# A change to a kernel

A Trainium2 kernel in raw Bass. Each change is traced through the code before it is run; then its result is given, and at the end why.

## The inputs

From the reference program:

~~~python
D_MODEL = 1024
BATCH = 1
SEQ = 512
DEPTH = 1
N_HEADS_A = 8
HEAD_DIM = 64
WIDTH_A = N_HEADS_A * HEAD_DIM
IDX_HEADS = 8
IDX_DIM = 64
TOPK_MAX = 256
N_HEADS_B = 8
WIDTH_B = N_HEADS_B * HEAD_DIM
N_BUCKETS = 32
MAX_DISTANCE = 128
PEER_HEADS = 8
N_KEYS = 128
N_EXPERTS = N_KEYS * N_KEYS
PEER_QDIM = 256
PEER_HALF = PEER_QDIM // 2
PEER_TOPK = 16
Q_BLOCK = 128
TOK_CHUNK = 128
EPS = 1e-6
IN_SPLIT_SIZES = (WIDTH_A, WIDTH_A, WIDTH_A,
                  IDX_HEADS * IDX_DIM, IDX_DIM, IDX_HEADS,
                  WIDTH_B, WIDTH_B, WIDTH_B,
                  D_MODEL, D_MODEL)
IN_WIDTH = 3 * WIDTH_A + IDX_HEADS * IDX_DIM + IDX_DIM + IDX_HEADS + 3 * WIDTH_B + 2 * D_MODEL
CHUNK = 64
N_META = 16
D_MIX = D_MODEL
D_ATTN = D_MIX // 2
N_HEADS = D_ATTN // HEAD_DIM
D_POOL = D_MIX - D_ATTN
POOL_WINDOWS = (2, 4, 8, 16)
N_POOL_GROUPS = len(POOL_WINDOWS)
POOL_GROUP_DIM = D_POOL // N_POOL_GROUPS
D_IN = 3 * D_ATTN + N_HEADS + D_POOL
def setup_inputs(seed=0):
    out = dict(first_inputs(seed))
    for name, value in second_inputs(seed + 1).items():
        if name != "x":
            out[name + "_2"] = value
    return out
def setup_inputs(seed=0):
    import zlib
    import numpy as np
    out = dict(_drawn_inputs(seed))
    spreads = {}
    factors = {'b_ada': 5.187,
     'norm1_g': 4.415,
     'norm2_g': 3.623,
     'rel_bias': 3.854,
     'q_norm_w_2': 6.209,
     'k_norm_w_2': 8.0}
    for name, (base, spread) in spreads.items():
        noise = np.random.default_rng([zlib.crc32(name.encode()), seed]).standard_normal(out[name].shape)
        drawn = base * np.exp(spread * noise) if base else spread * noise
        out[name] = __import__('jax').numpy.asarray(drawn.astype(out[name].dtype))
    for name, factor in factors.items():
        out[name] = (out[name] * factor).astype(out[name].dtype)
    return out
~~~

## The kernel

This version passes the check below. Parts that the changes do not touch are left out, as marked.

~~~python
import concourse.bass as bass
from concourse import mybir
from contextlib import ExitStack, contextmanager
P = 128
D = 1024
KT = D // P
T = 512
TT = T // P
META = 16
L2 = META + T
NH, DH = 8, 64
HP = NH // 2
TOPK = 128
BUCKETS = 32
REL = T + P - 1
PH, NK, PK = 8, 128, 16
ADA = 6 * D // P
# ... lines 18 to 21 left out
HIGHS = 2
SLOT = 8
ADA_SLOTS, ADA_FIRST = 6, 16
ADA_ORDER = [*range(8, 16), *range(8), *range(16, ADA)]
HEADS = TT * PH
FIRST, EARLY, LEAD = 1, 5, 6
PARTS, BEST_PART = 12, 7
# ... lines 29 to 35 stand in the diff
B_IN, B_V, B_POOL, B_OUT, B_UP, B_DOWN, BLOCK = 0, 12, 16, 17, 25, 69, 93
GROUPS = [(512 * g, min(512, FF * P - 512 * g)) for g in range(-(-FF * P // 512))]
UPS, DOWNS = 2 * FF, FF
LAST = FIRST_BLOCK + BLOCK + B_UP
TILES = FIRST_BLOCK + BLOCK + UPS + DOWNS
RING_TILES = LAST + UPS + DOWNS
V_QK, V_KI, V_WI, V_PROJ, V_OUT = 0, 20, 21, 22, 30
# ... lines 43 to 50 left out
LAST_ORDER = (0, 4, 12, 13, 14, 15, 1, 5, 2, 6, 3, 7, 8, 9, 10, 11, 16)
IN_ORDER = [tuple(range(12)), tuple(m for m in LAST_ORDER if m < 12)]
# ... lines 53 to 57 left out
def choose_plan():
    todo = [(c, p) for c in range(FIRST, HEADS) for p in range(PARTS)]
    at = [[] for _ in range(HEADS * PK)]
    for n in range(HEADS * PK):
        if n < PARTS // 2:
            at[n] += [todo.pop(0), todo.pop(0)]
        elif todo and (n // PK >= EARLY or n % PK < PARTS or n < PK + PARTS // 2):
            at[n].append(todo.pop(0))
    assert not todo
    return at
# ... lines 68 to 142 left out
def last_tiles():
    order = []
    for j, (_, width) in enumerate(GROUPS):
        per = D // width
        for up in range(2):
            order += [("gate up".split()[up], j, at, per) for at in range(KT // per)]
    return order + [("down", c, at, 2) for c in range(2) for at in range(FF // 2)]
LAST_TILES = last_tiles()
def last_tile(name, j, at=None):
    return max(i for i, t in enumerate(LAST_TILES) if t[0] == name and t[1] == j and at in (None, t[2]))
# ... lines 153 to 164 left out
        self.sem = sem
    def ready(self, n):
        return n + 1 + self.CREDIT
# ... lines 168 to 171 left out
        self.eng, self.sem, self.n, self.shift = eng, sem, 0, 0
# ... lines 173 to 185 left out
def program(nc, xT, metaT, cond, w_ada, small, onehot, rel_bias, w_stream, sub_keys, experts, outT, last_out):
# ... lines 187 to 191 left out
    with ctx:
        def sb(name, shape, dtype=f32):
            return ctx.enter_context(nc.sbuf_tensor(name, shape, dtype))
        place = {}
        def sb_placed(name, shape, dtype=f32):
            place[name] = -(-nc.sbuf_base // 32) * 32
            return sb(name, shape, dtype)
        def over(name, shape, other, dtype=f32r, start=0):
            return nc.alloc_sbuf_tensor_at(name, shape, dtype, offset=place[other] + 4 * start)
# ... lines 201 to 206 left out
        ring = sb_placed("ring", [P, SLOTS, D])
        ring_low = over("ring_low", [P, SLOTS, D], "ring")
        w_high = sb_placed("w_high", [P, HIGHS, D], f32r)
        vec = sb("vec", [P, SMALL])
        mod = sb("mod", [P, ADA])
# ... lines 212 to 242 left out
        def inside(a, at, *shape):
# ... lines 244 to 246 left out
            a = a[:, at:at + n]
# ... lines 248 to 252 left out
        qk = take(20, T)
        QI, KA, QA, KB, QB = 0, 4, 8, 12, 16
        ki = take(T)
# ... lines 256 to 258 left out
        gates = take(16, T)
# ... lines 260 to 262 left out
        logit = [sq[:, 0, 0:T], sq[:, 1, 0:T], take(T), take(T)]
        wi_rows = sq[0:NH, 0, 0:T]
        work = used[0]
        bias_rows = take(NH, T)
        y_low = [over("ya_low", [P, HP, T], "arena", start=work), over("yb_low", [P, HP, T], "arena", start=KB * T)]
        used[0] = work
        rel_row = take(2 * T)[0:NH, 0:REL]
        onehot_sb = take(1024)[0:BUCKETS, 0:REL]
        used[0] = 0
        y_high = [take_rounded("ya_high", HP, T), over("yb_high", [P, HP, T], "arena", start=QB * T)]
        merged_high = take_rounded("merged_high", KT, T)
        merged_low = over("merged_low", [P, KT, T], "arena", start=gates_at)
        used[0] = gates_at
        ada = take(ADA_SLOTS, D)
        v_high = take_rounded("v_high", 2, D)
        cvec = inside(arena, masks_at, D)
        used[0] = gates_at
        later = [None, inside(arena, used[0], 2, 2 * P), inside(arena, used[0] + 4 * P, 2, P)]
        relu = [take(T) for _ in range(2)]
        score = [None] + [take(P * (i + 1)) for i in range(1, TT)]
        az = [take(2, T - P * i) for i in range(TT)]
        early = {i: [None, None] for i in (3, 2)}
        for c in range(2):
            early[3][c], early[2][c] = take(2, P), take(2, 2 * P)
            assert c or used[0] <= gates_at + ADA_SLOTS * D
        late = {i: take(2, T - P * i) for i in (1, 0)}
        assert used[0] <= gates_at + 16 * T
# ... lines 290 to 294 left out
        h_tok = take(TT, D)
        rows_at = used[0]
        rows = take(SLOT, 2 * D)
        small_at = used[0]
        used[0] = h_tok_at + D
        keys = take(16, NK)
        qh = [take(T) for _ in range(2)]
        used[0] = small_at
        spare = over("spare", [P, 2 * D], "hn_high", f32)
        acc = spare[:].rearrange("p (a b) -> p a b", b=D)
# ... lines 305 to 329 left out
        tail_of_hn = nc.alloc_sbuf_tensor_at("hn_rest", [P, KT * L2 - 2 * D], f32, offset=place["hn_high"] + 8 * D)
        w_rest = nc.alloc_sbuf_tensor_at("w_rest", [P, 2 * D], f32, offset=place["w_high"])
# ... lines 332 to 335 left out
        v2_low = inside(arena, 8 * L2, 3, T)
        logs = inside(arena, 8 * L2 + 3 * T, WIDE[0])
        v2_late = inside(arena, h_tok_at, 2, T)
        square2 = inside(arena, h_tok_at + 2 * T, 3, WIDE[0])
# ... lines 340 to 353 left out
        last_high = over("last_high", [P, SLOTS, D], "arena", start=0)
# ... lines 355 to 360 left out
        assert 2 * (FF + KT) * PAIR + 1024 <= SLOT * 2 * D
        silu_rows = inside(tail_of_hn, 0, 2, 512)
        x_rows = inside(arena, h_tok_at, 2, D)
        out_rows = inside(arena, h_tok_at + 2 * D, 4, 512)
        psum = ctx.enter_context(nc.psum_tensor("psum", [P, 8 * 512], f32))
        def bank(b, width=512, start=0):
            return psum[:, b * 512 + start:b * 512 + start + width]
# ... lines 368 to 371 left out
        def wait_full(eng, g, *name):
            if g and name[0] in ("in", "v", "pool"):
                at = LAST_ORDER.index({"in": IN_ORDER[1][name[1]], "v": B_V + 3, "pool": B_POOL}[name[0]])
                eng.wait_ge(tile_done.sem, tile_done.ready(FIRST_BLOCK + BLOCK + at))
# ... lines 376 to 388 left out
        def z_both(step):
            i = TT - 1 - step % TT
            return psum[:, z_bank(step) * 512:(z_bank(step) + 2) * 512].rearrange("p (e c) -> p e c", e=2)[:, :, 0:T - P * i]
# ... lines 392 to 394 left out
        x_loaded, vec_loaded, meta_loaded, cond_loaded = (sem(n) for n in (
            "x_loaded", "vec_loaded", "meta_loaded", "cond_loaded"))
        onehot_loaded, rel_stored, bias_loaded, keys_loaded = (sem(n) for n in (
            "onehot_loaded", "rel_stored", "bias_loaded", "keys_loaded"))
        ada_ready = [sem(f"ada_ready{i}") for i in range(ADA_SLOTS)]
        rows_ready = [sem(f"rows_ready{i}") for i in range(SLOT)]
        out_stored = [sem(f"out_stored{a}") for a in range(2)]
        consts_done = sem("consts_done")
        cum_stored, cum_loaded = sem("cum_stored"), sem("cum_loaded")
        signals = {"pe": [], "act": [], "dve": [], "pool": []}
        def signal(engine, name):
            s = Signal(sem(name))
            signals[engine].append(s)
            return s
# ... lines 409 to 414 stand in the diff
        high_ready = signal("act", "high_ready")
        sq_ready = signal("act", "sq_ready")
        sq_used = signal("pe", "sq_used")
        root_ready = signal("act", "root_ready")
        hn_ready = signal("dve", "hn_ready")
        dense_dve = signal("dve", "dense_dve")
        dense_act = signal("act", "dense_act")
# ... lines 422 to 513 left out
        def _(sp_eng):
            eng = sp_eng
            def ada_load(n):
                if n >= ADA_SLOTS:
                    eng.wait_ge(ada_used.sem, ada_used.ready(n - ADA_SLOTS))
                eng.dma_start(ada[:, n % ADA_SLOTS, :], w_ada[ADA_ORDER[n]]).then_inc(ada_ready[n % ADA_SLOTS], 16)
# ... lines 520 to 530 left out
            eng.dma_start(cvec[:], cond.to_broadcast([P, D])).then_inc(cond_loaded, 16)
# ... lines 532 to 544 left out
            for n in range(ADA_FIRST, ADA_FIRST + ADA_SLOTS):
                ada_load(n)
            for m in range(FIRST_BLOCK - SLOTS - FIRST_BLOCK % SLOTS):
                refill(m + SLOTS)
                for n in range(ADA_FIRST + ADA_SLOTS + 2 * m, min(ADA_FIRST + ADA_SLOTS + 2 * m + 2, ADA)):
# ... lines 550 to 568 left out
        def _(pe):
            mm = nc.tensor.matmul
# ... lines 571 to 576 left out
            def part(a, *index):
                return tuple(half[index] for half in a)
            def product(out, a, b, start, stop):
                mm(out, a[0], b[0], start=start, stop=False)
                mm(out, a[0], b[1], start=False, stop=False)
                return mm(out, a[1], b[0], start=False, stop=stop)
            def mean_square(c, k):
                pe.wait_ge(sq_ready.sem, sq_ready.ready(SQ0[c] + k))
                mm(bank(3), mean_ones[:], sq[:, k % 2, META:], start=k == 0, stop=k == KT - 1)\
# ... lines 586 to 613 left out
            hn_parts = (hn_high, hn_low)
            pe.wait_ge(consts_done, 1)
            pe.wait_ge(onehot_loaded, 32)
            for a in range(2):
                w = min(512, REL - a * 512)
                last = mm(bank(4 + a, w)[0:NH, :], rel_sb[:], onehot_sb[:, a * 512:a * 512 + w], start=True, stop=True)
# ... lines 620 to 625 stand in the diff
                w = tile(S_QK, m)
                pe.wait_ge(dense_dve.sem, dense_dve.free(m, 2))
                dense(bank(m % 2), w, rhs).then_inc(tile_done.sem, 1)
            with pe.Fori(0, 4) as q:
                for j in range(4):
                    w = tile(S_QK + 4, j, q, 4)
# ... lines 632 to 639 left out
            def index_product(n):
# ... lines 641 to 643 left out
                mm(bank(4 + n % 2, P * (i + 1)), qk[r, QI + h // 2, i * P:(i + 1) * P],
# ... lines 645 to 661 left out
            for c in range(TT):
                last = mm(bank(6, NH, c * NH), wi_rows[:, c * P:(c + 1) * P], ident[0:NH, 0:NH], start=True, stop=True)
# ... lines 664 to 666 left out
            def z_product(out, q, e, i, start, stop):
                r = slice(64 * e, 64 * e + 64)
                return mm(out, qk[r, KB + q, i * P:(i + 1) * P], qk[r, QB + q, i * P:T], start=start, stop=stop)
            def z_pair(step):
# ... lines 671 to 673 left out
                for e in range(2):
                    z_product(bank(z_bank(step) + e, T - i * P), p, e, i, True, True).then_inc(z_done.sem, 1)
            def sums(step):
                p, i = step // TT, TT - 1 - step % TT
                pe.wait_ge(sp_gated.sem, sp_gated.ready(step))
                out = [bank(u_bank(step, e), T - i * P) for e in range(2)]
# ... lines 680 to 685 left out
                for e in range(2):
                    last = mm(out[e], neg_tri[:], sp_of(p, i)[:, e, :], start=False, stop=i == TT - 1)
                    if i < TT - 1:
                        last = mm(out[e][:, P:2 * P], neg_ones[:], sp_of(p, i + 1)[:, e, 0:P], start=False, stop=i == 2)
                    if i < 2:
                        last = mm(out[e][:, 2 * P:], neg_ones[:], later[i + 1][:, e, :], start=False, stop=True)
                    last.then_inc(u_done.sem, 1)
            def weighted(step):
# ... lines 694 to 697 left out
                for first, last in ((0, P), (P, T - i * P))[:1 + (i < TT - 1)]:
                    for e in range(2):
                        m = 2 * p + e
                        ins = mm(bank(7, last - first, i * P + first)[64 * e:64 * e + 64, :],
                                 v[:, i, (NH + m) * DH:(NH + m + 1) * DH], az[i][:, e, first:last],
                                 start=i == TT - 1, stop=i == 0 and first > 0)
                        if last == T - i * P:
# ... lines 705 to 718 left out
            def scores(s):
                q, i = s // TT, s % TT
                pe.wait_ge(s_taken.sem, s_taken.free(2 * s + 1, 2))
                for e in range(2):
                    r = slice(64 * e, 64 * e + 64)
                    mm(bank(2 + e, P * (i + 1)), qk[r, QA + q, i * P:(i + 1) * P], qk[r, KA + q, 0:P * (i + 1)],
# ... lines 725 to 740 left out
            def values(s):
# ... lines 742 to 745 left out
                for j in range(i + 1):
                    for e in range(2):
                        h = 2 * q + e
                        last = mm(bank(6 + q % 2, P, i * P)[64 * e:64 * e + 64, :], v[:, j, h * DH:(h + 1) * DH],
# ... lines 750 to 802 left out
            def key_scores(j, q=0, per=0):
                pe.wait_ge(dense_act.sem, dense_act.ready(A_WQ + q * per + j))
                pe.wait_ge(key_taken.sem, key_taken.free(q * per + j, 2))
                for i in range(TT):
                    last = mm(bank(2 + j % 2, P, i * P), qh[j % 2][:, i * P:(i + 1) * P],
                              keys[:, q * per + j, :], start=True, stop=True)
                last.then_inc(key_done.sem, 1)
            def token_rows(n):
# ... lines 811 to 814 left out
                for k in range(KT):
                    out = bank(6 if n == 0 else 2, P, k * P)
                    mm(out, hn_high[:, k, tokens], ident_r[:], start=True, stop=False)
                    last = mm(out, hn_low[:, k, tokens], ident_r[:], start=False, stop=True)
# ... lines 819 to 830 left out
            def combine(n):
# ... lines 832 to 834 left out
                for odd in range(2):
                    s = (n + odd) % SLOT
                    pe.wait_ge(diag_done.sem, diag_done.ready(n + odd))
                    for a in range(2):
                        for t in range(4):
                            k = slice(QUART * t, QUART * t + QUART)
                            b = t ^ (2 * odd + a)
                            last = mm(bank(4 + 2 * odd + a)[QUART * b:QUART * b + QUART, :], diag[k, s, :],
                                      rows[k, s, D + a * 512:D + (a + 1) * 512], start=c == 0, stop=c == P - 2)
                        if a == 1:
                            last.then_inc(rows_used.sem, 1)
            def turn(j, part_of):
# ... lines 847 to 855 left out
                for c in range(4):
                    own_k = slice((4 * part_of + c) * P, (4 * part_of + c + 1) * P)
                    mm(bank(0, P, c * P), acc[:, 0, own_k], own[0], start=True, stop=False)
                    last = mm(bank(0, P, c * P), acc[:, 1, own_k], own[1], start=False, stop=True)
                last.then_inc(f_done.sem, 1)
            def block2(g):
# ... lines 862 to 942 left out
                def in_product(r, ks):
                    w = stationary(B_IN + LAST_ORDER.index(IN_ORDER[1][r]))
                    b = taken("in", r) if 0 in ks else bank_of(g, "in", r)
                    for k in ks:
                        if r == 0:
                            pe.wait_ge(nt_ready.sem, nt_ready.ready(2 * g * KT + k))
                        last = mm(bank(b, wide), w[:, k, :], n_t[:, k, 0:wide], start=k == 0, stop=k == KT - 1)
                    if KT - 1 in ks:
                        last.then_inc(tile_done.sem, 1)
                def square_sum(r):
                    c = taken("square", r)
                    pe.wait_ge(square2_ready.sem, square2_ready.ready(g * 8 + r))
                    mm(bank(c, wide), half_ones[:], square2[:, r % 3, 0:wide], start=True, stop=True)\
                        .then_inc(bank_full[c], 1)
                def forget_gates():
                    b = taken("forget")
                    for k in range(KT):
                        last = mm(bank(b, wide)[0:NH, :], vec[:, B_FG + k * NH:B_FG + (k + 1) * NH], n_t[:, k, 0:wide],
                                  start=k == 0, stop=k == KT - 1)
                    last.then_inc(bank_full[b], 1)
                def value_rows(t, at):
                    w = weights(at).rearrange("p (k m) -> p k m", m=T)
                    for c in range(2):
                        if t == 0:
                            taken("v", c)
                        for k in range(2):
                            last = mm(bank(bank_of(g, "v", c)), n_t[:, 2 * t + k, meta + c * P:meta + (c + 1) * P],
                                      w[:, k, :], start=t + k == 0, stop=t + k == 4)
                    last.then_inc(tile_done.sem, 1)
                def pool_products():
                    w = stationary(B_POOL)
                    for c in range(4):
# ... lines 975 to 977 left out
                        last = mm(bank(b, PAIR, c % 2 * PAIR), w[:, c, :], pooled[g][:, c, :], start=True, stop=True)
                    last.then_inc(tile_done.sem, 1)
                for m in range(12 if g == 0 else 0):
# ... lines 981 to 983 left out
                    for k in range(KT):
                        if k == 4:
                            yield from ticks.until(T_IN + 2 * m + 1)
                        if k == 4 and 3 <= m < 11:
                            c = taken("square", m - 3)
                            pe.wait_ge(square2_ready.sem, square2_ready.ready(g * 8 + m - 3))
                            mm(bank(c, wide), half_ones[:], square2[:, (m - 3) % 3, 0:wide], start=True, stop=True)\
# ... lines 991 to 993 left out
                        last = mm(bank(b, wide), w[:, k, :], n_t[:, k, 0:wide], start=k == 0, stop=k == KT - 1)
# ... lines 995 to 998 left out
                for t in range(4 if g == 0 else 0):
                    for c in range(3):
                        yield from ticks.until(T_V + 3 * t + c)
                        if c == 0:
                            w = weights(B_V + t).rearrange("p (k m) -> p k m", m=T)
# ... lines 1004 to 1007 left out
                        for k in range(2):
                            last = mm(bank(b)[0:META if c == 2 else P, :], n_t[:, 2 * t + k, rows_of], w[:, k, :],
# ... lines 1010 to 1015 left out
                def scores(u):
# ... lines 1017 to 1026 left out
                    for at, upto in (((512, keys_to),) if keys_to > 512 else ()) + ((0, min(keys_to, 512)),):
                        out = bank(b, upto - at, at)
                        mm(out, q2[r, h // 2, q_tokens], k2[r, h // 2, at:upto], start=True, stop=False)
                        if g == 0:
                            mm(out, neg_pick[0:NH, h:h + 1].to_broadcast([NH, P]), cum[0:NH, at:upto],
                               start=False, stop=False)
                        from_mask = max(at, first_mask)
                        last = mm(bank(b, upto - from_mask, from_mask), ident[:],
                                  masked[g][:, from_mask - first_mask:upto - first_mask], start=False, stop=True)
                        last.then_inc(bank_full[b + (at == 512)], 1)
# ... lines 1037 to 1049 left out
                def values(u):
# ... lines 1051 to 1060 left out
                    mm(out, v_meta[0:META, own_h], prob_t[u % 2][0:META, 4, :], start=True, stop=False)
                    for j in range(i + 1):
                        last = mm(out, v2[j][:, own_h], prob_t[u % 2][:, j, :], start=False, stop=j == i)
# ... lines 1064 to 1100 left out
                for m in range(KT):
# ... lines 1102 to 1106 left out
                    for k in range(KT):
                        if k == 4:
                            yield from ticks.until(T_O + 2 * m + 1)
                        last = mm(bank(b, PAIR), w[:, k, :], mix[:, k, :], start=k == 0, stop=k == KT - 1)
# ... lines 1111 to 1121 left out
                for t in range(2 * FF):
# ... lines 1123 to 1125 left out
                    for k in range(KT):
# ... lines 1127 to 1130 left out
                        last = mm(bank(b, PAIR), w[:, k, :], n_t[:, k, 0:PAIR], start=k == 0, stop=k == KT - 1)
                    last.then_inc(tile_done.sem, 1)
                for m in range(KT):
                    b = bank_of(g, "down", m)
                    for f in range(FF):
# ... lines 1136 to 1143 left out
                        last = mm(bank(b, PAIR), w[:, f % 8, :], act_ff[f], start=f == 0, stop=f == FF - 1)
# ... lines 1145 to 1170 left out
        def _(act):
            op = nc.scalar.activation
            start(act, "act")
            steps = Steps(act, own["act"])
            def hold():
                act.sem_inc(held["act"], 1)
            act.dma_start(vec[:], small).then_inc(vec_loaded, 16)
            act.dma_start(rel_sb[:], rel_bias).then_inc(onehot_loaded, 16)
# ... lines 1179 to 1184 stand in the diff
                if same >= 0 and not S_V + 2 <= n < S_V + 4 and not S_WQ + 2 <= n < S_WQ + 4:
                    act.wait_ge(tile_done.sem, tile_done.ready(same))
                op(rounded(n), ring[:, n % SLOTS, :], ACT.Copy).then_inc(w_rounded.sem, 1)
            def high_parts(c, first, shift=None):
                for k in range(KT):
                    act.wait_ge(normed.sem, normed.ready(c * KT + k))
                    if shift is None:
# ... lines 1192 to 1213 left out
            high_parts(0, META, mod[:, 0:KT])
# ... lines 1215 to 1252 left out
            def weights(step, e):
                i = TT - 1 - step % TT
                act.wait_ge(u_masked.sem, u_masked.ready(2 * step + e))
                op(az[i][:, e, :], bank(u_bank(step, e), T - i * P), ACT.Exp).then_inc(a_done.sem, 1)
# ... lines 1257 to 1303 left out
            for m in (0, 8, 4, 12):
                op(gates[:, m:m + 4, :], gates[:, m:m + 4, :], ACT.Sigmoid).then_inc(gates_done.sem, 1)
                if m != 0:
                    high(S_PROJ + 2 + (8, 4, 12).index(m))
# ... lines 1308 to 1310 left out
            high_parts(1, META, mod[:, 24:32])
# ... lines 1312 to 1365 left out
            def sum_out(j):
                act.wait_ge(rows_used.sem, rows_used.ready(j * P + P - 1))
                act.wait_ge(f_done.sem, f_done.free(j, 1))
                op(acc[:], psum[:, 4 * 512:8 * 512].rearrange("p (a b) -> p a b", b=D), ACT.Copy)\
                    .then_inc(acc_done.sem, 1)
            def block2(g):
# ... lines 1372 to 1383 left out
                def last_rows():
# ... lines 1385 to 1387 left out
                    for i in range(len(LAST_TILES)):
# ... lines 1389 to 1392 left out
                        for j, (_, width) in enumerate(GROUPS):
                            if i == last_tile("gate", j) + 1:
                                act.wait_ge(tile_done.sem, tile_done.ready(LAST + i - 1))
                                for t in range(2):
                                    if j:
                                        act.wait_ge(act_done.sem, act_done.ready(2 * j - 2 + t))
                                    op(silu_rows[:, t, 0:width], bank(t, width), ACT.Silu).then_inc(silu_done.sem, 1)
# ... lines 1400 to 1471 left out
                def take_pool(c):
                    b = full("pool", c // 2)
                    ins = op(mix[:, 4 + c, :], bank(b, PAIR, c % 2 * PAIR), ACT.Copy, scale=vec[:, PS + c:PS + c + 1])
# ... lines 1475 to 1542 left out
                if g:
# ... lines 1544 to 1552 left out
                    for u in range(19):
# ... lines 1554 to 1558 left out
                        for r in range(3, 12):
                            if LAST_DENSE.index((r, 1)) // 2 == u:
# ... lines 1561 to 1594 left out
                for f in range(FF):
# ... lines 1596 to 1599 left out
                    steps(op(silu[:, f % 2, :], bank(b, PAIR), ACT.Silu))
# ... lines 1601 to 1632 left out
        def _(pool):
# ... lines 1634 to 1636 left out
            for a, value in ((ident, 0.0), (ones, 1.0), (neg_ones, -1.0), (neg_tri, -1.0),
                             (half_ones, 0.0), (mean_ones, 1.0 / D), (eps, EPS), (causal, 0.0), (strict, 0.0)):
# ... lines 1639 to 1660 left out
            nc.gpsimd.dma_start(bias_rows, bass.AP(tensor=rel_dram.tensor, offset=rel_dram.offset,
                                                 ap=[[1, P], [REL + 1, NH], [1, T]])).then_inc(bias_loaded, 16)
# ... lines 1663 to 1672 left out
            def gather(n):
# ... lines 1674 to 1680 left out
                nc.gpsimd.indirect_dma_start(
                    rows[:, s, :], None, experts,
                    bass.IndirectOffsetOnAxis(ap=eidx[:, n // P % 2, n % P:n % P + 1], axis=0)).then_inc(rows_ready[s], 16)
# ... lines 1684 to 1691 left out
        def _(dve):
# ... lines 1693 to 1698 left out
                steps.wait()
                hold()
            def stt(out, a, s, b, op0, op1):
                return V.scalar_tensor_tensor(out=out, in0=a, scalar=s, in1=b, op0=op0, op1=op1)
            def ttr(out, a, b, op0, op1, accum):
                return V.tensor_tensor_reduce(out=out, in0=a, in1=b, scale=1.0,
                                              scalar=0.0 if op1 == ALU.add else -TAKEN,
# ... lines 1706 to 1713 stand in the diff
                steps(V.tensor_tensor(mod[:, first:last], mod[:, first:last], vec[:, B_ADA + first:B_ADA + last], ALU.add))
            def low(n):
                dve.wait_ge(w_rounded.sem, w_rounded.ready(n))
                V.tensor_tensor(ring_low[:, n % SLOTS, :], ring[:, n % SLOTS, :], rounded(n).bitcast(f32), ALU.subtract)\
                    .then_inc(w_split.sem, 1)
            def root(c):
                dve.wait_ge(root_ready.sem, root_ready.ready(MS[c]))
            dve.wait_ge(cond_done.sem, cond_done.ready(0))
            for n in range(KT):
                ada_tile(n)
            dve.wait_ge(vec_loaded, 16)
            dve.wait_ge(ada_used.sem, ada_used.ready(KT - 1))
            steps(V.tensor_tensor(mod[:, 8:16], mod[:, 8:16], vec[:, B_ADA + 8:B_ADA + 16], ALU.add))
            ada_tile(KT)
            steps.wait()
            steps(stt(gain1[:], mod[:, 8:16], 1.0, vec[:, G1:G1 + KT], ALU.add, ALU.mult))
            def norm(c, first, gain, parts, shift=None, dst=hn):
                if c:
                    root(c)
                for k in range(KT + 2):
# ... lines 1734 to 1736 left out
                    if k >= 2:
                        c = k - 2
                        dve.wait_ge(high_ready.sem, high_ready.ready(parts * KT + c))
                        high = hn_high[:, c, first:].bitcast(f32)
                        stt(hn_low[:, c, first:], hn[:, c, first:], shift[:, c:c + 1], high,
                            ALU.add, ALU.subtract).then_inc(hn_ready.sem, 1)
            def low_part(low, raw, high):
                steps(V.tensor_copy(high, raw))
                steps.wait()
# ... lines 1746 to 1755 stand in the diff
                    low(k - 1)
                if k >= 2:
                    c = k - 2
                    dve.wait_ge(high_ready.sem, high_ready.ready(c))
                    stt(hn_low[:, c, META:], hn[:, c, META:], mod[:, c:c + 1], hn_high[:, c, META:].bitcast(f32),
                        ALU.add, ALU.subtract).then_inc(hn_ready.sem, 1)
# ... lines 1762 to 1769 left out
            for m in range(20):
# ... lines 1771 to 1776 left out
                for n in range(ADA_FIRST + 2 * m, min(ADA_FIRST + 2 * m + 2, ADA)):
                    ada_tile(n)
            ada_bias(ADA_FIRST, ADA)
# ... lines 1780 to 1786 left out
            steps(stt(gain2[:], mod[:, 32:40], 1.0, vec[:, G2:G2 + KT], ALU.add, ALU.mult))
# ... lines 1788 to 1791 left out
            def masks():
                for i in range(1, TT):
# ... lines 1794 to 1797 left out
                    steps(V.tensor_tensor(score[i][:, w - P:w], score[i][:, w - P:w], causal[:], ALU.add))
# ... lines 1799 to 1807 left out
            def add_head(n):
# ... lines 1809 to 1813 left out
                else:
                    dve.wait_ge(relu_used.sem, relu_used.ready(n - 1))
                    ins = stt(score[i], relu[n % 2][:, 0:w], wi[:, i, h:h + 1], score[i], ALU.mult, ALU.add)
# ... lines 1817 to 1833 left out
            def softplus(step):
# ... lines 1835 to 1839 left out
                stt(sp_of(p, i), z_both(step), 0.0, az[i], ALU.max, ALU.add).then_inc(sp_done.sem, 1)
# ... lines 1841 to 1848 left out
            def add_later(step):
# ... lines 1850 to 1852 left out
                if i == 2:
                    steps(V.tensor_tensor(later[2], sp_of(p, 2)[:, :, P:], sp_of(p, 3), ALU.add))
                else:
                    own_sp = sp_of(p, 1)
                    steps(V.tensor_tensor(later[1][:, :, 0:P], own_sp[:, :, P:2 * P], sp_of(p, 2)[:, :, 0:P], ALU.add))
                    steps(V.tensor_tensor(later[1][:, :, P:], own_sp[:, :, 2 * P:], later[2], ALU.add))
                tell(dve, steps, later_ready)
            def mask_out(step, e):
                dve.wait_ge(u_done.sem, u_done.ready(2 * step + e))
                u = bank(u_bank(step, e), P)
                V.tensor_tensor(u, u, strict[:], ALU.add).then_inc(u_masked.sem, 1)
# ... lines 1864 to 1879 left out
            for s in range(-1, S + 1):
# ... lines 1881 to 1884 left out
                for n in (2 * s + 2, 2 * s + 3) if s + 1 < S else ():
# ... lines 1886 to 1889 left out
                    steps(V.tensor_tensor(lg, bank(2 + n % 2, w), bias_rows[:, 2 * q + n % 2, 0:w][:, ::-1], ALU.add))
                    steps.wait()
                    V.tensor_tensor_reduce(out=lg, in0=lg, in1=mask[i], scale=1.0, scalar=-TAKEN, op0=ALU.add,
# ... lines 1893 to 1900 left out
            for q in range(2):
                for j in range(4):
# ... lines 1903 to 1909 left out
                    steps(V.tensor_tensor(gates[:, m, :], gates[:, m, :], gates[:, m + 8, :], ALU.add))
# ... lines 1911 to 1914 left out
            for m in range(KT):
                dve.wait_ge(tile_done.sem, tile_done.ready(S_OUT + m))
                stt(x[:, m, META:], bank(OUT_BANK[m % 2]), mod[:, 16 + m:17 + m], x[:, m, META:], ALU.mult, ALU.add)\
                    .then_inc(dense_dve.sem, 1)
                low(S_OUT + m + 2)
            norm(1, META, gain2, 1, mod[:, 24:32])
            def bc(a, dims, axis):
                return a.unsqueeze(axis).to_broadcast(dims)
            def choose(n):
# ... lines 1924 to 1946 left out
                steps(V.tensor_tensor(cand[:], bc(top[:, 0, :], [P, PK, PK], 2), bc(top[:, 1, :], [P, PK, PK], 1), ALU.add))
# ... lines 1948 to 1979 left out
                steps(V.tensor_reduce(epart[:], hots, AX, ALU.add))
                steps.wait()
                steps(stt(eidx[:, j % 2, h * PK:(h + 1) * PK], epart[:, 0, :], float(NK), epart[:, 1, :], ALU.mult, ALU.add))
# ... lines 1983 to 1990 left out
            def dots(n):
# ... lines 1992 to 1994 left out
                ttr(u, u, h_tok[:, n // P, :], ALU.mult, ALU.add, pre[:, s:s + 1]).then_inc(pre_done.sem, 1)
# ... lines 1996 to 2003 left out
            def block2(g):
# ... lines 2005 to 2021 left out
                def last_rows():
# ... lines 2023 to 2032 left out
                    for i in range(len(LAST_TILES) + 1):
# ... lines 2034 to 2051 left out
                        for c in range(2):
                            if i == last_tile("down", c) + 1:
# ... lines 2054 to 2056 left out
                                for t in range(2):
                                    V.tensor_tensor(out_rows[:, 2 * c + t, :], bank(6 + t if c == 0 else t),
                                                    x_rows[:, t, c * 512:(c + 1) * 512], ALU.add).then_inc(o_ready.sem, 1)
                        last_lows(i + 2)
                if g == 0:
                    steps(V.tensor_scalar(neg_pick[0:NH, :], ident[0:NH, 0:NH], -1.0, None, ALU.mult))
                    for c, scale in enumerate((0.125, -0.125)):
                        steps(V.tensor_scalar(col[:, 12 + c:13 + c], vec[:, QN:QN + 1], scale, None, ALU.mult))
# ... lines 2065 to 2075 left out
                def scale_in(r):
# ... lines 2077 to 2080 left out
                    gain = col[:, 12 + g:13 + g] if m < 4 else vec[:, QN + 1:QN + 2]
# ... lines 2082 to 2085 left out
                def forget_sums():
                    b = full("forget")
                    steps(V.tensor_scalar(forget[0:NH, 0:wide], bank(b, wide)[0:NH, :], vec[0:NH, BF:BF + 1], None, ALU.add))
# ... lines 2089 to 2091 left out
                def cumulate():
# ... lines 2093 to 2095 left out
                    steps(V.tensor_tensor_scan(cum[0:NH, cols], ones[0:NH, 0:1].to_broadcast([NH, wide]),
                                               forget[0:NH, 0:wide], 0.0, ALU.mult, ALU.add))
                    steps.wait()
                    if g:
                        steps(V.tensor_scalar(cum[0:NH, cols], cum[0:NH, cols], cum[0:NH, lo - 1:lo], None, ALU.add))
                        steps.wait()
                    dve.sem_inc(cum_ready.sem, 1)
                def trailing_means(c):
# ... lines 2104 to 2106 left out
                    src, at = u, 0
                    for a in range(c + 1):
                        yield
                        dst = sums_of[g][a % 2]
                        at += 1 << a
                        steps(V.tensor_tensor(dst[:, at:META + PAIR], src[:, at:META + PAIR],
                                              src[:, at - (1 << a):META + PAIR - (1 << a)], ALU.add))
# ... lines 2114 to 2118 left out
                def row_top(u):
# ... lines 2120 to 2123 left out
                    if g:
# ... lines 2125 to 2130 left out
                        steps(ttr(prob[u % 2][:, 0:keys_to], cum_rows[:, u // 2, 0:keys_to],
                                  psum[:, b * 512:b * 512 + keys_to], ALU.add, ALU.min, col[:, u % 2:u % 2 + 1]))
# ... lines 2133 to 2162 left out
                else:
# ... lines 2164 to 2169 left out
                    for u in range(17):
# ... lines 2171 to 2176 left out
                        for r in range(8, 12):
                            if LAST_DENSE.index((r, 1)) // 2 + 1 == u:
                                for _ in trailing_means(r - 8):
                                    pass
                for m in range(KT):
                    yield from ticks.until(T_O + 2 * m + 4)
                    b = full("out", m)
                    steps(V.tensor_tensor(x[:, m, tokens], bank(b, PAIR), x[:, m, tokens], ALU.add))
# ... lines 2185 to 2204 left out
                for m in range(KT):
# ... lines 2206 to 2210 left out
                    steps(V.tensor_tensor(outb[:, m % 2, :], bank(b, PAIR), x[:, m, tokens], ALU.add))
# ... lines 2212 to 2217 left out
            for n in range(FIRST):
                for part_of, _ in enumerate(choose(n)):
                    if part_of in (4, 9):
                        low(S_WQ + 4 + (4, 9).index(part_of))
            low(S_WQ + 6)
            low(S_WQ + 7)
            steps(V.tensor_tensor(ident_quart, ident[:, 0:QUART], ident[:, QUART:2 * QUART], ALU.add))
            for t in range(2, 4):
                steps.wait()
                steps(V.tensor_tensor(ident_quart, ident_quart, ident[:, QUART * t:QUART * (t + 1)], ALU.add))
# ... lines 2228 to 2254 left out
def tiles(w):
    k, m = w.shape
    return w.reshape(k // P, P, m // P, P).transpose(2, 1, 0, 3).reshape(m // P, P, k)
def columns(vector):
    return vector.reshape(-1, P).T
def kernel(**inputs):
    import numpy as np
    import concourse.bacc as bacc
    from concourse.bass_utils import run_bass_kernel_spmd
    a = {n: np.asarray(v) for n, v in inputs.items()}
    w_in = a["w_in"][0]
    cut = np.split(w_in, np.cumsum([512, 512, 512, 512, 64, 8, 512, 512, 512, 1024]), axis=1)
    qa, ka, va, qi, ki, wi, qb, kb, vb, ga, gb = cut
    w_in2 = a["w_in_2"][0]
    q2, k2, v2, fg, u2 = np.split(w_in2, np.cumsum([512, 512, 512, 8]), axis=1)
    pad = lambda w, m: np.concatenate([w, np.zeros((w.shape[0], m - w.shape[1]), w.dtype)], axis=1)
    both = np.concatenate([a["w_proj_a"][0], a["w_proj_b"][0]], axis=0)
    gate, up = tiles(a["w_gate_2"][0]), tiles(a["w_up_2"][0])
    down = tiles(a["w_down_2"][0])
    down = np.concatenate([down, np.zeros((KT, P, (24 - FF) * P), down.dtype)], axis=2)
    down = down.reshape(KT, P, 3, D).transpose(0, 2, 1, 3).reshape(3 * KT, P, D)
    pools = pad(a["w_pool_2"][0].transpose(1, 0, 2).reshape(P, 4 * P), D)[None]
    v_rows = v2.reshape(4, 2, P, 512).transpose(0, 2, 1, 3).reshape(4, P, D)
    wide_tiles = lambda w: w.reshape(-1, D // w.shape[1], P, w.shape[1]).transpose(0, 2, 1, 3).reshape(-1, P, D)
    last = [wide_tiles(a[n][0][:, at:at + width]) for at, width in GROUPS for n in ("w_gate_2", "w_up_2")]
    last += [wide_tiles(a["w_down_2"][0][:, c * 512:(c + 1) * 512]) for c in range(2)]
    stream = np.concatenate([
        tiles(np.concatenate([qi, ka, qa, kb, qb], axis=1)), tiles(np.concatenate([ki, ki], axis=1)),
        tiles(pad(wi, P)), tiles(np.concatenate([va, vb, ga, gb], axis=1)), tiles(both),
        tiles(a["w_out"][0]), tiles(a["peer_wq"][0]), tiles(np.concatenate([q2, k2, u2], axis=1)),
        v_rows, pools, tiles(a["w_out_2"][0]),
        np.stack([gate, up], axis=1).reshape(2 * FF, P, D), down, *last], axis=0)
    assert stream.shape[0] == TILES, stream.shape
    twice = lambda w: np.concatenate([w, w])
    small = np.concatenate([
        columns(a["b_ada"][0]), columns(a["norm1_g"][0]), columns(a["norm2_g"][0]), columns(a["final_g"]),
# ... lines 2291 to 2297 stand in the diff
    bucket = np.where(dist < BUCKETS // 2, np.maximum(dist, 0), np.minimum(far, BUCKETS - 1))
# ... lines 2299 to 2305 stand in the diff
    }
    arrays = {n: np.ascontiguousarray(v) for n, v in arrays.items()}
    nc = bacc.Bacc("TRN2", target_bir_lowering=False, num_devices=1)
    args = [nc.dram_tensor(n, v.shape, mybir.dt.from_np(v.dtype), kind="ExternalInput").ap()
            for n, v in arrays.items()]
    out = [nc.dram_tensor(n, shape, mybir.dt.float32, kind="ExternalOutput").ap()
           for n, shape in (("outT", (D, PAIR)), ("last_out", (PAIR, D)))]
    program(nc, *args, *out)
    r = run_bass_kernel_spmd(nc, [arrays], core_ids=[0])
    return np.concatenate([r.results[0]["outT"].T, r.results[0]["last_out"]])[None]
~~~

## The check

Each version is built for the chip and then run in the instruction-level simulator with its race detector on. The run must end, and the outputs must be finite and agree with the reference within bounds. A version can fail by a data race, a semaphore race, a deadlock, NaN or inf, wrong values, a read of memory that it has not written, or a refusal by the build. The simulator fills memory that was never written with NaN and refuses most reads of bytes that still belong to an earlier tile.

## Change 1, to the kernel above

~~~diff
--- before.py
+++ after.py
@@ -29,7 +29,9 @@
 IDX_SCALE = 64 ** -0.5 * 8 ** -0.5
 B_ADA, G1, G2, GF, N1, N2, QN, PS, BF = 0, 48, 56, 64, 72, 80, 88, 90, 94
 B_FG = 96
-SMALL = B_FG + KT * NH
+B_C = B_FG + KT * NH
+SMALL = B_C + KT
+ADA_PRODUCTS = (9, 11, 13)
 S_QK, S_KI, S_WI, S_V, S_GATE = 0, 20, 21, 22, 30
 S_PROJ, S_OUT, S_WQ = 46, 54, 62
 FIRST_BLOCK = 78
@@ -409,6 +411,7 @@
         tile_done = signal("pe", "tile_done")
         ada_used = signal("dve", "ada_used")
         cond_done = signal("act", "cond_done")
+        shift_done = signal("pe", "shift_done")
         w_rounded = signal("act", "w_rounded")
         w_split = signal("dve", "w_split")
         normed = signal("dve", "normed")
@@ -620,6 +623,16 @@
             last.then_inc(rel_done.sem, 1)
             for k in range(KT):
                 mean_square(0, k)
+            def shift_products(c, n):
+                j = n % ADA_SLOTS
+                pe.wait_ge(ada_ready[j], 16 * (n // ADA_SLOTS + 1))
+                for k in range(KT):
+                    last = mm(bank((6, 7, 2)[c], 1), ada[:, j, k * P:(k + 1) * P], vec[:, B_C + k:B_C + k + 1],
+                              start=k == 0, stop=k == KT - 1)
+                last.then_inc(shift_done.sem, 1)
+            pe.wait_ge(cond_done.sem, cond_done.ready(1))
+            for c, n in enumerate(ADA_PRODUCTS):
+                shift_products(c, n)
             rhs = part(hn_parts, ALL, ALL, slice(META, L2))
             first_two(S_QK, 0)
             for m in range(2, 4):
@@ -1179,6 +1192,8 @@
             act.dma_start(onehot_sb, onehot).then_inc(onehot_loaded, 16)
             act.wait_ge(cond_loaded, 16)
             op(cvec[:], cvec[:], ACT.Silu).then_inc(cond_done.sem, 1)
+            act.wait_ge(vec_loaded, 16)
+            op(vec[:, B_C:B_C + KT], vec[:, B_C:B_C + KT], ACT.Silu).then_inc(cond_done.sem, 1)
             def high(n):
                 act.wait_ge(ring_ready[n % SLOTS], 16 * (n // SLOTS + 1))
                 same = n - (4 if S_V + 4 <= n < S_GATE + 2 or S_WQ + 4 <= n < S_WQ + 6 else 2)
@@ -1706,8 +1721,14 @@
                                               op0=op0, op1=op1, accum_out=accum)
             def ada_tile(n):
                 j = n % ADA_SLOTS
+                at = ADA_ORDER[n]
+                if n in ADA_PRODUCTS:
+                    c = ADA_PRODUCTS.index(n)
+                    dve.wait_ge(shift_done.sem, shift_done.ready(c))
+                    V.tensor_tensor(mod[:, at:at + 1], bank((6, 7, 2)[c], 1), vec[:, B_ADA + at:B_ADA + at + 1], ALU.add)\
+                        .then_inc(ada_used.sem, 1)
+                    return
                 dve.wait_ge(ada_ready[j], 16 * (n // ADA_SLOTS + 1))
-                at = ADA_ORDER[n]
                 ttr(ada[:, j, :], ada[:, j, :], cvec[:], ALU.mult, ALU.add, mod[:, at:at + 1]).then_inc(ada_used.sem, 1)
             def ada_bias(first, last):
                 dve.wait_ge(ada_used.sem, ada_used.ready(last - 1))
@@ -1746,10 +1767,13 @@
                 steps(V.tensor_tensor(low, raw, high.bitcast(f32), ALU.subtract))
             for k in range(KT + 2):
                 if k < KT:
-                    if k + 1 < KT:
+                    if KT + k in ADA_PRODUCTS:
+                        ada_tile(KT + k)
+                    if k + 1 < KT and KT + k + 1 not in ADA_PRODUCTS:
                         ada_tile(KT + k + 1)
                     dve.wait_ge(ada_used.sem, ada_used.ready(KT + k))
-                    steps(V.tensor_tensor(mod[:, k:k + 1], mod[:, k:k + 1], vec[:, B_ADA + k:B_ADA + k + 1], ALU.add))
+                    if KT + k not in ADA_PRODUCTS:
+                        steps(V.tensor_tensor(mod[:, k:k + 1], mod[:, k:k + 1], vec[:, B_ADA + k:B_ADA + k + 1], ALU.add))
                     if k == 0:
                         root(0)
                 if k in (1, 2):
@@ -2291,7 +2315,12 @@
         columns(a["norm1_w_2"][0]), columns(a["norm2_w_2"][0]), columns(twice(a["q_norm_w_2"][0])),
         columns(twice(a["k_norm_w_2"][0])), columns(a["pool_scale_2"][0]),
         np.concatenate([a["b_fgate_2"][0], np.zeros(P - NH, w_in.dtype)])[:, None],
-        np.zeros((P, 1), w_in.dtype), fg.reshape(KT, P, NH).transpose(1, 0, 2).reshape(P, KT * NH)], axis=1)
+        np.zeros((P, 1), w_in.dtype), fg.reshape(KT, P, NH).transpose(1, 0, 2).reshape(P, KT * NH),
+        columns(a["c"].reshape(D))], axis=1)
+    ada = a["w_ada"][0].T.reshape(ADA, P, D).copy()
+    for n in ADA_PRODUCTS:
+        at = ADA_ORDER[n]
+        ada[at] = tiles(a["w_ada"][0][:, at * P:(at + 1) * P])[0]
     dist = np.arange(REL) - (P - 1)
     far = BUCKETS // 2 + (np.log(np.maximum(dist, 1).astype(np.float32) / (BUCKETS // 2))
                           / np.float32(np.log(128 / (BUCKETS // 2))) * (BUCKETS // 2)).astype(np.int32)
@@ -2299,7 +2328,7 @@
     onehot = (np.arange(BUCKETS)[:, None] == bucket[None]).astype(np.float32)
     arrays = {
         "xT": a["x"][0].T, "metaT": a["meta_tokens_2"].T, "cond": a["c"],
-        "w_ada": a["w_ada"][0].T.reshape(ADA, P, D), "small": small, "onehot": onehot,
+        "w_ada": ada, "small": small, "onehot": onehot,
         "rel_bias": a["rel_bias"], "w_stream": stream,
         "sub_keys": a["peer_sub_keys"][0].reshape(2 * PH, NK, P).transpose(2, 0, 1),
         "experts": np.concatenate([a["peer_u"][0], a["peer_v"][0]], axis=1),
~~~

### Trace

1. The hunks in order.
   - Constants: `B_C = 96 + 64 = 160`, `SMALL = 168`, `ADA_PRODUCTS = (9, 11, 13)`. `vec` grows by 32 bytes per partition.
   - Signals: `shift_done` on "pe".
   - PE: `shift_products` reads `ada` slots and `vec` columns 160 to 167, and writes column 0 of banks 6, 7 and 2.
   - ACT: a wait on `vec_loaded`, then Silu in place on `vec[:, 160:168]`, with a second increment of `cond_done`.
   - DVE `ada_tile`: for n = 9, 11, 13 it waits `shift_done`, adds the bias from PSUM into `mod`, and increments `ada_used`.
   - DVE norm loop: product tiles move one trip later and their separate bias add is skipped.
   - Host: `small` gets the `c` columns; three tiles of `w_ada` are laid out anew.

2. Column offsets. The pieces before the new one are 48 + 8+8+8 (72), 8+8 (88), 1+1 (90), 4 (94), 1 (95), 1 (96), 64 (160). `columns(a["c"].reshape(D))` is [128, 8], so columns 160 to 167, width 168 = `SMALL`. Column k, partition p holds c[128k+p].

3. Is the product right? `ADA_ORDER[9]` = 1, `[11]` = 3, `[13]` = 5. `tiles(w[:, at*P:(at+1)*P])[0]` gives element (p, 128k+m) = w[128k+p, 128at+m]. The stationary operand `ada[:, j, k*P:(k+1)*P]` has p as contraction and m as output, and the moving operand is silu(c)[128k+p]. Eight matmuls sum over k into [128, 1], with `start` at k = 0 and `stop` at k = 7. This is mod[128at+m] before bias. The host writes `ada[at]` with the same `at`, on a `.copy()`. The values match the former dot product up to rounding.

4. Operands. `take` gives fp32 from the arena, `vec` is fp32, and both are in SBUF at partition 0. The output is fp32 within one bank. The DVE add has one PSUM tensor input and one SBUF input, which the Trainium skill's PSUM page permits (at most one tensor input from PSUM). `mod` is in SBUF.

5. Who writes `vec[:, 160:168]` before PE reads it? ACT issues `act.dma_start(vec[:], small)`, then `act.wait_ge(vec_loaded, 16)`, then Silu. The full 16 means that all data landed. PE does `pe.wait_ge(cond_done.sem, cond_done.ready(1))`, i.e. 2 + CREDIT. The two increments are both ACT's and come in its order, so DVE's `ready(0)` still means `cvec` is finished. DVE reads of `vec` elsewhere use other columns. Nothing printed reads columns 160 and up except ACT's Silu and PE.

6. Do PE's waits on the slots hold?
   - n = 9: slot 3, wait 32 (loads 3 and 9). n = 11: slot 5, wait 32. n = 13: slot 1, wait 48 (loads 1, 7, 13).
   - Load 9 waits `ada_used.ready(3)`, so DVE's in-place `ttr` on slot 3 has finished.
   - The next loads of those slots are 15, 17 and 19, waiting `ada_used.ready(9)`, `ready(11)`, `ready(13)`. DVE's increments for those come from adds issued after `dve.wait_ge(shift_done...)`, and `shift_done` is on the eighth matmul. PE completes in program order, so all eight reads are over before the reload. The semaphore cannot run beyond the awaited value either.

7. DVE loop by hand. Tile 8 is issued before the loop.
   - k = 0: 8 is no product; 9 is one, so nothing is issued. Wait `ready(8)`, bias column 0, `root(0)`.
   - k = 1: `ada_tile(9)`, `ada_tile(10)`, wait `ready(9)`, no bias add.
   - k = 2: 11 is skipped; wait `ready(10)`, bias column 2.
   - k = 3: tiles 11 and 12, wait `ready(11)`.
   - k = 4: 13 is skipped; bias column 4.
   - k = 5: tiles 13 and 14, wait `ready(13)`.
   - k = 6: tile 15, bias column 6. k = 7: no new tile, bias column 7.
   The order is 8, 9, ..., 15 without gap, so each `ada_used` count keeps its meaning. Each column gets its bias once; `ada_bias(ADA_FIRST, ADA)` starts at 16.

8. Is the `mod[:, 1]` write complete before its readers, now that it is not in `steps`? The add increments `ada_used`, and at k = 1 DVE waits `ada_used.ready(9)` itself. DVE's `stt(hn_low..., mod[:, c:c+1], ...)` comes at k = 3. ACT's reader waits `normed.ready(1)`. The increment of `normed` is in a part left out, yet a shift column must be used after its completion wait in that trip, and for the product columns that wait is the printed `ready(KT + k)`. The same holds for columns 3 and 5.

9. Cycle search. PE now stands at the products before `first_two`, so it needs load 13 first. Load 13 waits `ada_used.ready(7)`, from DVE's tiles 0 to 7, which precede anything DVE waits on from PE. Loads 14 and 15 wait `ready(8)` and `ready(9)`; PE does not need them. `root(0)` at k = 0 needs PE's `mean_square`, issued before the products. At k = 1 DVE waits `shift_done.ready(0)`, which PE reaches with load 9. At k = 5 it waits `ready(2)`, which needs only load 13.
   SP's lines between loads are left out. Could one wait on PE's first tile? Before the change DVE needed load 13 at k = 4, ahead of its low parts for columns 2 to 7, so tile products over all eight columns could not have been a condition for load 13. ACT's new wait is on a DMA which ACT itself issued earlier. `low(0)` and `low(1)` need `high(0)` and `high(1)`, for which `same` is negative: no PE wait. No cycle appears.

10. Banks. At this point PE has written 4 and 5 (`rel`) and 3 (`mean_square`). Columns in 6, 7 and 2 are fresh. While DVE reads bank 6 at k = 1, PE may write 7 or 2, or later the dense banks `bank(m % 2)`, 0 and 1. Can PE reach another use of 2, 6 or 7 before DVE's read of bank 2 at k = 5? The body of `first_two` is left out, but m = 2 onwards uses full `hn_parts`, and `hn_high`/`hn_low` column 7 is finished by DVE at k = 9, signalled by `hn_ready`. The printed uses (among them `bank(6, NH, c * NH)`, `z_bank`, `bank(2 + e, ...)`) lie after the dense tiles. DVE's bank 2 read is therefore over. Each product has its own bank, so no `start` falls on a bank that DVE is reading.

11. Smaller matters. `shift_done` is in `signals["pe"]`, made before the engines' bodies, and so gets its credit like `tile_done`. One more semaphore is needed; the total is not printed. Growth of 32 bytes is small. Rebinding `c` and `n` in PE's body touches no printed closure, as these take them as arguments or bind them themselves. Rounding of three shift columns changes.

12. Weighing. No fault was found in layout, counts or order. The riskiest new access is PE's read of `ada` slots that SP reloads. It closes with `dve.wait_ge(shift_done.sem, shift_done.ready(c))` ahead of the `ada_used` increment which `ada_load(n + 6)` awaits. Residual risk lies in unseen SP lines and in the body of `first_two`. The forecast is a pass.

Verdict before the run: it passes the check (chance of passing: 88 in 100).

### Result

The version passed the check.

## Why change 1 passed

A near version failed with a data race:

~~~text
PsumBankConflict: PSUM bank conflict (core 0): PE WRITE(psum) and the earlier DVE READ(psum) both use PSUM bank 6, partitions 0-31, and nothing orders them: the earlier instruction is DVE instruction #23 and engine PE is only synchronized with DVE instructions through #12.
Prior Instruction I-18010 : DVE TensorTensor wait:S[shift_done]>=5 out=[dt.float32@mod_set+1:[[48, 128], [1, 1]]] in=[dt.float32@psum_set+3072:[[4096, 128], [1, 1]], dt.float32@vec_set+1:[[168, 128], [1, 1]]] op=AluOpType.add  update:S[ada_used]++1
[cut]
~~~

From that version to this one:

~~~diff
--- before.py
+++ after.py
@@ -628,5 +628,5 @@
                 pe.wait_ge(ada_ready[j], 16 * (n // ADA_SLOTS + 1))
                 for k in range(KT):
-                    last = mm(bank(6, 1, c), ada[:, j, k * P:(k + 1) * P], vec[:, B_C + k:B_C + k + 1],
+                    last = mm(bank((6, 7, 2)[c], 1), ada[:, j, k * P:(k + 1) * P], vec[:, B_C + k:B_C + k + 1],
                               start=k == 0, stop=k == KT - 1)
                 last.then_inc(shift_done.sem, 1)
@@ -1726,5 +1726,5 @@
                     c = ADA_PRODUCTS.index(n)
                     dve.wait_ge(shift_done.sem, shift_done.ready(c))
-                    V.tensor_tensor(mod[:, at:at + 1], bank(6, 1, c), vec[:, B_ADA + at:B_ADA + at + 1], ALU.add)\
+                    V.tensor_tensor(mod[:, at:at + 1], bank((6, 7, 2)[c], 1), vec[:, B_ADA + at:B_ADA + at + 1], ALU.add)\
                         .then_inc(ada_used.sem, 1)
                     return
~~~

The change lets PE compute the three shift columns in a row, while DVE fetches each one from PSUM later. PE's only waits between products are `ada_ready[j]` and, before the first, `cond_done`; neither orders a product behind DVE's read of the previous one. What keeps this right is `bank((6, 7, 2)[c], 1)` on both sides: each product has a bank to itself, so the next product never touches the bank being read.

The near version used `bank(6, 1, c)`: three different columns of bank 6. Its message names DVE reading at element 3072, column 0 of bank 6, after `S[shift_done]>=5`, and a PE write in the same bank, with PE synchronized only through DVE #12 while the read is #23. The PE instruction is cut; it is likely a matmul of the second product, the next PE write to bank 6.

The rule is on the Trainium skill's PSUM page and in the message: two engines conflict by bank and 32-partition quadrant, disjoint columns included. Slot reuse holds separately: DVE increments `ada_used` for a product tile only after waiting on `shift_done`, so SP's reload follows the matmuls.

The trace in hindsight. The forecast was right. Step 10 decided it: "Each product has its own bank, so no `start` falls on a bank that DVE is reading." Step 12 put the slot reload first as the riskiest access, though the near run broke on the bank.



Step 8 rested on an unseen `normed` increment, step 9 on SP's left-out loads, step 10 on `first_two` and on banks 6, 7 and 2 being unused earlier, step 11 on an unprinted semaphore total. The pass settles these for the simulator; behaviour on a chip was not run.

To carry over. When a change lets PE produce several small PSUM results and DVE may read one while PE writes the next, check that any such read and write that nothing orders lie in different banks (or quadrants); separate columns of one bank do not suffice.
